# Moving the last four column tiles of the first shift vector from matmuls to VectorE row reductions inside the first value-projection loop

A Trainium2 kernel in Tile, reviewed for correctness before it was run.

## The reference

~~~python
import jax, jax.numpy as jnp
from jax import lax
import numpy as np
D_MODEL = 2048
BATCH = 1
SEQ = 512
DEPTH = 1
CTX_LEN = 256
GRID_W = 64
D_MIX = D_MODEL
GLA_HEADS = 4
GLA_DK = 128
GLA_DV = 256
GLA_KW = GLA_HEADS * GLA_DK
GLA_VW = GLA_HEADS * GLA_DV
GATE_RANK = 16
GATE_NORM = 16.0
CHUNK = 64
CONV_W = D_MIX - GLA_VW
CONV_K = 3
FFN_HIDDEN = -(-8 * D_MODEL // (3 * 256)) * 256
IN_COLS = 2 * GLA_KW + 2 * GLA_VW + 2 * GATE_RANK + 3 * CONV_W
EPS = 1e-6
kernel_name = "hymba_style_gla_shortconv_flow_block"
def rmsnorm(x, g):
    x32 = x.astype(jnp.float32)
    y = x32 * lax.rsqrt(jnp.mean(x32 * x32, axis=-1, keepdims=True) + EPS)
    return y.astype(x.dtype) * g
def modulate(h, shift, scale):
    return h * (1.0 + scale) + shift
def split_proj(p):
    sizes = [GLA_KW, GLA_KW, GLA_VW, GLA_VW, GATE_RANK, GATE_RANK, CONV_W, CONV_W, CONV_W]
    idx = np.cumsum(sizes)[:-1].tolist()
    return jnp.split(p, idx, axis=-1)
def gla_chunked(q, k, v, log_a, s0):
    b_, n, h, _ = q.shape
    dv = v.shape[-1]
    nc = n // CHUNK
    def blk(t):
        return t.reshape(b_, nc, CHUNK, h, t.shape[-1]).transpose(0, 3, 1, 2, 4)
    q, k, v, log_a = blk(q), blk(k), blk(v), blk(log_a)
    cum = jnp.cumsum(log_a, axis=3)
    last = cum[:, :, :, -1:, :]
    q_e = q * jnp.exp(cum)
    k_e = k * jnp.exp(-cum)
    tri = jnp.tril(jnp.ones((CHUNK, CHUNK), dtype=bool))
    scores = jnp.where(tri, jnp.einsum('bhnid,bhnjd->bhnij', q_e, k_e), 0.0)
    o_intra = jnp.einsum('bhnij,bhnjv->bhniv', scores, v)
    ds = jnp.einsum('bhnjd,bhnjv->bhndv', k * jnp.exp(last - cum), v)
    decay = jnp.exp(last[:, :, :, 0, :])
    def step(s, inp):
        d, u = inp
        return d[..., None] * s + u, s
    s_final, s_prev = lax.scan(step, s0, (jnp.moveaxis(decay, 2, 0), jnp.moveaxis(ds, 2, 0)))
    s_prev = jnp.moveaxis(s_prev, 0, 2)
    o = o_intra + jnp.einsum('bhnid,bhndv->bhniv', q_e, s_prev)
    return o.transpose(0, 2, 3, 1, 4).reshape(b_, n, h, dv), s_final
def gla_bidir(q, k, v, la_f, la_b, s0_f, s0_b):
    o_f, s_f = gla_chunked(q, k, v, la_f, s0_f)
    flip = lambda t: jnp.flip(t, axis=1)
    o_b, s_b = gla_chunked(flip(q), flip(k), flip(v), flip(la_b), s0_b)
    return o_f + flip(o_b), s_f, s_b
def gla_inputs(q, k, v, lf, lb, w_gf, b_gf, w_gb, b_gb):
    b_, n = q.shape[:2]
    heads = lambda t, d: t.reshape(b_, n, GLA_HEADS, d).astype(jnp.float32)
    qh = heads(q, GLA_DK) * (GLA_DK ** -0.5)
    kh = heads(k, GLA_DK)
    vh = heads(v, GLA_DV)
    la_f = heads(jax.nn.log_sigmoid((lf @ w_gf + b_gf).astype(jnp.float32)) / GATE_NORM, GLA_DK)
    la_b = heads(jax.nn.log_sigmoid((lb @ w_gb + b_gb).astype(jnp.float32)) / GATE_NORM, GLA_DK)
    return qh, kh, vh, la_f, la_b
def conv_grid(u, w):
    b_, n, ch = u.shape
    rows = n // GRID_W
    gp = jnp.pad(u.reshape(b_, rows, GRID_W, ch), ((0, 0), (0, 0), (CONV_K // 2, CONV_K // 2), (0, 0)))
    y = sum(w[j] * gp[:, :, j:j + GRID_W] for j in range(CONV_K))
    return y.reshape(b_, n, ch)
def conv_seq(u, w):
    n = u.shape[1]
    up = jnp.pad(u, ((0, 0), (CONV_K // 2, CONV_K // 2), (0, 0)))
    return sum(w[j] * up[:, j:j + n] for j in range(CONV_K))
def mix_output(o_gla, g, cb, cc, cx, conv_fn, conv_w, gla_g, w_out):
    b_, n = g.shape[:2]
    o32 = o_gla * lax.rsqrt(jnp.mean(o_gla * o_gla, axis=-1, keepdims=True) + EPS)
    o = (o32.astype(g.dtype) * gla_g).reshape(b_, n, GLA_VW) * jax.nn.silu(g)
    y_conv = cb * conv_fn(cc * cx, conv_w)
    return jnp.concatenate([o, y_conv], axis=-1) @ w_out
def swiglu(h, wg, wu, wd):
    return (jax.nn.silu(h @ wg) * (h @ wu)) @ wd
def setup_inputs(seed: int = 0) -> dict:
    key = jax.random.key(seed)
    ks = jax.random.split(key, 24)
    nrm = lambda k, shape, s: jax.random.normal(k, shape, jnp.float32) * s
    D, L = D_MODEL, DEPTH
    return {
        "x": nrm(ks[0], (BATCH, SEQ, D), 1.0),
        "c": nrm(ks[1], (BATCH, D), 1.0),
        "ctx": nrm(ks[2], (BATCH, CTX_LEN, D), 1.0),
        "c_ctx": nrm(ks[3], (D,), 1.0),
        "w_mod": nrm(ks[4], (L, D, 6 * D), 0.5 * D ** -0.5),
        "b_mod": nrm(ks[5], (L, 6 * D), 0.01),
        "norm1_g": 1.0 + nrm(ks[6], (L, D), 0.05),
        "norm2_g": 1.0 + nrm(ks[7], (L, D), 0.05),
        "w_in": nrm(ks[8], (L, D, IN_COLS), D ** -0.5),
        "w_gate_f": nrm(ks[9], (L, GATE_RANK, GLA_KW), GATE_RANK ** -0.5),
        "b_gate_f": nrm(ks[10], (L, GLA_KW), 0.1),
        "w_gate_b": nrm(ks[11], (L, GATE_RANK, GLA_KW), GATE_RANK ** -0.5),
        "b_gate_b": nrm(ks[12], (L, GLA_KW), 0.1),
        "gla_norm_g": 1.0 + nrm(ks[13], (L, GLA_DV), 0.05),
        "conv_w": nrm(ks[14], (L, CONV_K, CONV_W), CONV_K ** -0.5),
        "w_out": nrm(ks[15], (L, D_MIX, D), D_MIX ** -0.5),
        "w_ffn_gate": nrm(ks[16], (L, D, FFN_HIDDEN), D ** -0.5),
        "w_ffn_up": nrm(ks[17], (L, D, FFN_HIDDEN), D ** -0.5),
        "w_ffn_down": nrm(ks[18], (L, FFN_HIDDEN, D), FFN_HIDDEN ** -0.5),
        "final_g": 1.0 + nrm(ks[19], (D,), 0.05),
    }
def reference(x, c, ctx, c_ctx, w_mod, b_mod, norm1_g, norm2_g, w_in, w_gate_f, b_gate_f,
              w_gate_b, b_gate_b, gla_norm_g, conv_w, w_out, w_ffn_gate, w_ffn_up, w_ffn_down,
              final_g):
    b_ = x.shape[0]
    for i in range(DEPTH):
        mx = jax.nn.silu(c) @ w_mod[i] + b_mod[i]
        mc = jax.nn.silu(c_ctx) @ w_mod[i] + b_mod[i]
        sh1, sc1, gt1, sh2, sc2, gt2 = [t[:, None, :] for t in jnp.split(mx, 6, axis=-1)]
        sh1c, sc1c, gt1c, sh2c, sc2c, gt2c = jnp.split(mc, 6, axis=-1)
        hc = modulate(rmsnorm(ctx, norm1_g[i]), sh1c, sc1c)
        qc, kc, vc, gc, lfc, lbc, cbc, ccc, cxc = split_proj(hc @ w_in[i])
        qh, kh, vh, la_f, la_b = gla_inputs(qc, kc, vc, lfc, lbc, w_gate_f[i], b_gate_f[i],
                                             w_gate_b[i], b_gate_b[i])
        s0 = jnp.zeros((b_, GLA_HEADS, GLA_DK, GLA_DV), jnp.float32)
        o_c, s_f, s_b = gla_bidir(qh, kh, vh, la_f, la_b, s0, s0)
        hx = modulate(rmsnorm(x, norm1_g[i]), sh1, sc1)
        q, k, v, g, lf, lb, cb, cc, cx = split_proj(hx @ w_in[i])
        qh, kh, vh, la_f, la_b = gla_inputs(q, k, v, lf, lb, w_gate_f[i], b_gate_f[i],
                                             w_gate_b[i], b_gate_b[i])
        o_x, _, _ = gla_bidir(qh, kh, vh, la_f, la_b, s_f, s_b)
        mix = mix_output(o_x, g, cb, cc, cx, conv_grid, conv_w[i], gla_norm_g[i], w_out[i])
        x_next = x + gt1 * mix
        h2 = modulate(rmsnorm(x_next, norm2_g[i]), sh2, sc2)
        x_next = x_next + gt2 * swiglu(h2, w_ffn_gate[i], w_ffn_up[i], w_ffn_down[i])
        if i < DEPTH - 1:
            mix_c = mix_output(o_c, gc, cbc, ccc, cxc, conv_seq, conv_w[i], gla_norm_g[i], w_out[i])
            ctx = ctx + gt1c * mix_c
            h2c = modulate(rmsnorm(ctx, norm2_g[i]), sh2c, sc2c)
            ctx = ctx + gt2c * swiglu(h2c, w_ffn_gate[i], w_ffn_up[i], w_ffn_down[i])
        x = x_next
    return rmsnorm(x, final_g)
_drawn_inputs = setup_inputs
def setup_inputs(seed=0):
    import zlib
    import numpy as np
    out = dict(_drawn_inputs(seed))
    spreads = {}
    factors = {'ctx': 3.25,
     'c_ctx': 4.959,
     'b_mod': 3.826,
     'norm2_g': 3.762,
     'w_gate_f': 3.641,
     'b_gate_f': 8.0,
     'w_gate_b': 3.18,
     'b_gate_b': 8.0,
     'gla_norm_g': 7.403}
    for name, (base, spread) in spreads.items():
        noise = np.random.default_rng([zlib.crc32(name.encode()), seed]).standard_normal(out[name].shape)
        drawn = base * np.exp(spread * noise) if base else spread * noise
        out[name] = __import__('jax').numpy.asarray(drawn.astype(out[name].dtype))
    for name, factor in factors.items():
        out[name] = (out[name] * factor).astype(out[name].dtype)
    return out
~~~

## The kernel before

This version passed the check below.

Parts that the change does not touch are left out, as marked.

~~~python
from contextlib import ExitStack
import concourse.bass as bass
import concourse.tile as tile
from concourse import mybir
from concourse._compat import with_exitstack
F32 = mybir.dt.float32
F32R = mybir.dt.float32r
U8 = mybir.dt.uint8
AF = mybir.ActivationFunctionType
ALU = mybir.AluOpType
P = 128
D = 2048
KD = D // P
SEQ = 512
CTX = 256
NX = SEQ // P
NCT = CTX // P
HEADS = 4
DK = 128
DV = 256
CHUNK = 64
GRID_W = 64
CONV_T = 8
FFN = 5632
HT = FFN // P
HALF = SEQ // 2
NB = 512
NBD = D // NB
NPU = FFN // NB
GROUPS = (8, 8, 6)
MIX1, MIX2 = (8, 9, 10, 11, 0, 1, 2, 3), (12, 13, 4, 5, 14, 15, 6, 7)
EPS = 1e-6
GATE_NORM = 16.0
QSCALE = DK ** -0.5
C_G1, C_G2, C_BMOD, C_GLA, C_CONV = 0, 16, 32, 128, 130
NCOLS = 154
B_ID, B_ONE = range(2)
B_TRIF, B_TRIB, B_SUFF, B_SUFB, B_MF, B_MB, B_ONE16, B_SELX, B_SELC = range(9)
NID, NBLK = 2, 9
S_SEL, S_QUAD = 0, 2
NSM = 34
@with_exitstack
def tile_hybrid_block(
    ctx: ExitStack,
    tc: tile.TileContext,
    xT, cT, xr, ccol, crow, fgrow, cid, cst, sm, cols, gates,
    wsc, wsh, wm2, wk, wv, wl, wq, wg, wc, wo, wu, wd,
    out,
):
    nc = tc.nc
    ALL = slice(None)
    cpool = ctx.enter_context(tc.tile_pool(name="cpool", bufs=1))
    wpool = ctx.enter_context(tc.tile_pool(name="wpool", bufs=1))
    xpool = ctx.enter_context(tc.tile_pool(name="xpool", bufs=24))
    es_ps = ExitStack()
    pspool = es_ps.enter_context(tc.tile_pool(name="pspool", bufs=1, space=bass.MemoryType.PSUM))
    es_ep = ExitStack()
    epool = es_ep.enter_context(tc.tile_pool(name="epool", bufs=1, side="right"))
    es_hc = ExitStack()
    hcpool = es_hc.enter_context(tc.tile_pool(name="hcpool", bufs=1, side="right"))
    def big(dtype=F32):
        return xpool.tile([P, SEQ], dtype, tag="t", name="big")
    def hbig(dtype=F32, name="hbig"):
        return xpool.tile([P, SEQ], dtype, tag="h", name=name, bufs=32)
    def bank(name="bank"):
        return pspool.tile([P, 512], F32, tag="g", name=name, bufs=5)
    def abank(name="abank"):
        return pspool.tile([P, 512], F32, tag="a", name=name, bufs=3)
    def banks6():
        return [abank("acc6") for _ in range(3)] + [bank("acc6") for _ in range(3)]
    def mm(o, l, r, start, stop):
        nc.tensor.matmul(o, l, r, start=start, stop=stop, skip_group_check=True)
    def mm3(o, l, r, start, stop):
        mm(o, l[1], r[0], start, False)
        mm(o, l[0], r[1], False, False)
        mm(o, l[0], r[0], False, stop)
    def sl(pair, *idx):
        return pair[0][idx], pair[1][idx]
    def split(hi, lo, src, eng=None):
        nc.scalar.copy(hi, src)
        (eng or nc.vector).tensor_tensor(lo, src, hi, op=ALU.subtract)
    def split_scaled(hi, lo, src, scale):
        nc.scalar.activation(hi, src, AF.Copy, scale=scale)
        nc.vector.scalar_tensor_tensor(lo, src, scale, hi.bitcast(F32), op0=ALU.mult, op1=ALU.subtract)
    def split_shifted(hi, lo, src, shift):
        nc.scalar.activation(hi, src, AF.Identity, bias=shift)
        nc.vector.scalar_tensor_tensor(lo, src, shift, hi.bitcast(F32), op0=ALU.add, op1=ALU.subtract)
    def load_raw(src):
        n = src.shape[-1]
        r = wpool.tile([P, 1024], F32, tag="raw", name="raw", bufs=4)
        nc.sync.dma_start(r[:, :n], src)
        return r[:, :n]
    def load_w(src, k, eng=None):
        r = load_raw(src)
        n = r.shape[-1]
        hi = wpool.tile([P, 1024], F32R, tag="whi", name="whi", bufs=3)
        lo = wpool.tile([P, 1024], F32R, tag="wlo", name="wlo", bufs=3)
# ... lines 98 to 102 left out
    def col(i):
        return colt[:, i : i + 1]
    def rsqrt_of_sum(pool, s, scale, n):
        ms = pool.tile([P, n], F32, tag="rs_m", name="rs_m", bufs=2)
        t = pool.tile([P, n], F32, tag="rs_t", name="rs_t", bufs=2)
        r = pool.tile([P, n], F32, tag="rs_r", name="rs_r", bufs=2)
        nc.vector.tensor_scalar(ms, s, scale, EPS, op0=ALU.mult, op1=ALU.add)
        nc.scalar.activation(t, ms, AF.Sqrt)
        nc.vector.reciprocal(r, t)
        nc.vector.tensor_tensor(t, r, r, op=ALU.mult)
        nc.vector.tensor_tensor(t, t, ms, op=ALU.mult)
        nc.vector.tensor_scalar(t, t, -0.5, 1.5, op0=ALU.mult, op1=ALU.add)
        nc.vector.tensor_tensor(r, r, t, op=ALU.mult)
        return r
    def row_bcast(ps, pool, r):
        for tt in range(r.shape[-1]):
            dg = pool.tile([P, P], F32, tag="rb_d", name="rb_d", bufs=2)
            nc.vector.tensor_scalar(dg, ident, r[:, tt : tt + 1], None, op0=ALU.mult)
            mm(tok(ps, tt), ones, dg, tt == 0, True)
    cidt = cpool.tile([P, NID, P], F32, name="cidt")
    smt = cpool.tile([P, NSM], F32, name="smt")
    colt = cpool.tile([P, NCOLS], F32, name="colt")
    modacc = cpool.tile([P, 64, 2], F32, name="modacc")
    modv = cpool.tile([P, 64], F32, name="modv")
    gsc2 = cpool.tile([P, KD], F32, name="gsc2")
    cbc = epool.tile([P, D], F32, name="cbc")
    cstt = epool.tile([P, NBLK, P], F32, name="cstt")
    gatet = hcpool.tile([33, 2, 512], F32, name="gatet")
    lfT = hcpool.tile([33, SEQ + CTX], F32, name="lfT")
    maskt = epool.tile([P, 2, SEQ], U8, name="maskt")
# ... lines 133 to 135 left out
    ccolt = hcpool.tile([P, KD, 2], F32, name="ccolt")
    silsh = hcpool.tile([P, 2, KD, 32], F32, tag="lg", name="silsh")
    sil, shs = silsh[:, 0], silsh[:, 1]
    bsc1 = hcpool.tile([P, KD], F32, name="bsc1")
    nc.sync.dma_start(ccolt, ccol)
    nc.vector.memset(sil, 0.0)
    nc.gpsimd.memset(shs, 0.0)
    nc.scalar.activation(sil[:, 0, 2:4], sil[:, 0, 2:4], AF.Silu)
    nc.scalar.activation(sil[:, :, 0:2], ccolt, AF.Silu)
    def mod_cols(src, c0, n):
        pm = bank("pm")
        w = n * P
        nk = SEQ // w
        for k0 in range(0, KD, nk):
            r = big().rearrange("p (k n) -> p k n", n=w)
            nc.sync.dma_start(r, src[k0 : k0 + nk, :, c0 * P : c0 * P + w].rearrange("k p n -> p k n"))
            for kk in range(nk):
                k = k0 + kk
                j = 32 * (k % 4)
                mm(pm[j : j + 32, :w], sil[:, k, :], r[:, kk, :], k < 4, k >= 12)
        if src is wsc and c0 == 0:
            nc.sync.dma_start(smt, sm)
            nc.sync.dma_start(colt, cols)
            nc.vector.tensor_scalar(bsc1, colt[:, C_BMOD + KD : C_BMOD + 2 * KD], 1.0, None, op0=ALU.add)
            wk0.append(load_w(wk[0], 2))
        tm = hcpool.tile([P, 512], F32, tag="tm", name="tm", bufs=1)
        nc.scalar.copy(tm[:, :w], pm[:, :w])
# ... lines 163 to 166 left out
    hx, hc, wk0 = [], [], []
    saccx, saccc = big(), big()[:, :CTX]
    sc_at, sc_n = {0: 1, 1: 1, 2: 2, 4: 2, 6: 2, 8: 2, 10: 2, 12: 2, 14: 2}, {}
    def scaled_chunk(i):
        if i in sc_at:
            pcs = mod_cols(wsc, i, sc_at[i])
            for c in range(sc_at[i]):
                gx = hcpool.tile([P, 2], F32, tag="gx", name="gx", bufs=4)
                nc.vector.tensor_scalar(gx, pcs[:, 2 * c : 2 * c + 2], bsc1[:, i + c : i + c + 1], col(C_G1 + i + c),
                                        op0=ALU.add, op1=ALU.mult)
                sc_n[i + c] = gx
        gx = sc_n[i]
        xt = big()
        nc.sync.dma_start(xt, xT[:, i, :])
        ct = big()[:, :CTX]
        nc.sync.dma_start(ct, cT[:, i, :])
        for n, src, acc, dst, q in ((SEQ, xt, saccx, hx, 0), (CTX, ct, saccc, hc, 1)):
            if q == 0:
                if i % 2:
                    both = wpool.tile([P, 2, n], F32R, tag="ch", name="hhl", bufs=8)
# ... lines 187 to 196 left out
            else:
                sq = hcpool.tile([P, n], F32, tag=f"sq{q}", name="sq", bufs=2)
                nc.scalar.activation(sq, src, AF.Square)
                nc.gpsimd.tensor_tensor(acc, acc, sq, op=ALU.add)
    accs = banks6()
    acck, accc = accs[:HEADS], accs[HEADS:]
    scaled_chunk(0)
    for i in range(KD):
        if i % 2 == 0:
            wkp = load_w(wk[i // 2], 2) if i else wk0[0]
        if i + 1 < KD:
            scaled_chunk(i + 1)
        for h in range(HEADS):
            mm3(acck[h], sl(wkp, ALL, i % 2, slice(h * P, h * P + P)), hx[i], i == 0, i == KD - 1)
        for tt in range(NCT):
            mm3(accc[tt], sl(hc[i], ALL, slice(tt * P, tt * P + P)), sl(wkp, ALL, i % 2), i == 0, i == KD - 1)
    nc.sync.dma_start(cidt, cid)
    nc.sync.dma_start(cstt, cst)
    nc.sync.dma_start(gatet, gates)
    for d in range(2):
        for tt in range(NX):
            nc.gpsimd.tensor_copy(maskt[:, d, tt * P : tt * P + P], cstt[:, B_MF + d, :])
    kT, kc = [], []
    for h in range(HEADS):
        kT.append(big())
        (nc.scalar.copy if h % 2 else nc.vector.tensor_copy)(kT[h], acck[h])
    for tt in range(NCT):
        kc.append(big())
        (nc.scalar.copy if tt % 2 else nc.vector.tensor_copy)(kc[tt], accc[tt])
    pss = bank("pss")
    for tt in range(NX):
        mm(pss[:, tt : tt + 1], tok(saccx, tt), onecol, tt == 0, True)
    for tt in range(NCT):
        mm(pss[:, NX + tt : NX + tt + 1], tok(saccc, tt), onecol, False, True)
    r6 = rsqrt_of_sum(hcpool, pss[:, : NX + NCT], 1.0 / D, NX + NCT)
    rbx, rbc = big(), big()[:, :CTX]
    for dst, r in ((rbx, r6[:, :NX]), (rbc, r6[:, NX:])):
        pr = bank("pr")
        row_bcast(pr, hcpool, r)
        nc.scalar.copy(dst, pr[:, : dst.shape[-1]])
    wlt = big()
    wl3 = wlt.rearrange("p (k n) -> p k n", n=32)
    vx = [[None, None] for _ in range(HEADS)]
    vc = [[None, None] for _ in range(NCT)]
    hraw = {}
    def shift_chunk(i):
        for n, h, rb, q in ((SEQ, hx[i], rbx, 0), (CTX, hc[i], rbc, 1)):
            t = big() if q == 0 else hcpool.tile([P, n], F32, tag="sq1", name="ht", bufs=2)
            nc.gpsimd.tensor_tensor(t, h[0].bitcast(F32), h[1].bitcast(F32), op=ALU.add)
            nc.vector.tensor_tensor(t, t, rb, op=ALU.mult)
            sh = shs[:, i, q : q + 1]
            if q == 0:
                nc.vector.tensor_scalar(t, t, sh, None, op0=ALU.add)
                split(h[0], h[1], t)
                hraw[i] = t
            else:
                split_shifted(h[0], h[1], t, sh)
    def stat(i, tt):
        if tt < NX:
            return sl(hx[i], ALL, slice(tt * P, tt * P + P))
        return sl(hc[i], ALL, slice((tt - NX) * P, (tt - NX) * P + P))
    def lf_part(pl, g):
        for j in range(4):
            mm(pl[32 * j : 32 * j + 32, :], wl3[:, 4 * g + j, :], hraw[4 * g + j], g == 0, g == 3)
    def lf_finish(pl, a, n):
        t = hcpool.tile([P, SEQ], F32, tag="lfs", name="lfs", bufs=1)
        nc.scalar.copy(t[:, :n], pl[:, :n])
        ps = bank("ps")
        mm(ps[:32, :n], smt[:, S_QUAD : S_QUAD + 32], t[:, :n], True, True)
        nc.scalar.copy(lfT[:32, a : a + n], ps[:32, :n])
    nc.sync.dma_start(wlt, wl.rearrange("p k n -> p (k n)"))
    nc.vector.memset(lfT[32:33, :], 1.0)
    accv = banks6()
    pl = bank("pl")
    for i in range(KD):
        if i % 2 == 0:
            wvp = load_w(wv[0, i // 2], 2)
        for tt in range(NX + NCT):
            mm3(accv[tt], stat(i, tt), sl(wvp, ALL, i % 2), i == 0, i == KD - 1)
        if i % 4 == 3:
            pcs = mod_cols(wsh, i - 3, 4)
            for c in range(4):
                nc.vector.tensor_scalar(shs[:, i - 3 + c, 0:2], pcs[:, 2 * c : 2 * c + 2], col(C_BMOD + i - 3 + c),
                                        None, op0=ALU.add)
        if i >= 4:
            shift_chunk(i - 4)
        if i in (8, 12):
            lf_part(pl, i // 4 - 2)
    for tt in range(NX):
        for hh in range(2):
            if tt % 2 == 0:
                vx[hh][tt // 2] = xpool.tile([P, 2, DV], F32, tag="t", name="vx")
            nc.scalar.activation(vx[hh][tt // 2][:, tt % 2, :], accv[tt][:, hh * DV : hh * DV + DV], AF.Copy,
                                 scale=r6[:, tt : tt + 1])
    for tt in range(NCT):
        vc[tt][0] = big()
        nc.vector.tensor_scalar(vc[tt][0], accv[NX + tt], r6[:, NX + tt : NX + tt + 1], None, op0=ALU.mult)
    for h in range(HEADS):
        nc.vector.tensor_tensor(kT[h], kT[h], rbx, op=ALU.mult)
    nc.sync.dma_start(cbc, crow.partition_broadcast(P))
    nc.scalar.activation(cbc, cbc, AF.Silu)
    nmod, owed = [0], [0.0]
    pend, behind, unit = [], [0], []
    def mod_some(n, last):
        owed[0] += 2 * n
        while owed[0] >= 1 and (pend or nmod[0] < 2 * last):
            owed[0] -= 1
            if nmod[0] < 2 * last:
                j, hf = divmod(nmod[0], 2)
                src = wm2[j][:, hf * 1024 : hf * 1024 + 1024]
                if behind[0] and nmod[0] % 3:
                    w = gp.tile([P, 1024], F32, tag="wm", name="wm", bufs=2)
                    nc.gpsimd.tensor_copy(w[:, 0:1], unit[0])
                    nc.gpsimd.dma_start(w, src)
                elif behind[0]:
                    w = wpool.tile([P, 1024], F32, tag="raw", name="raw", bufs=4)
                    nc.gpsimd.tensor_copy(w[:, 0:1], unit[0])
                    nc.gpsimd.dma_start(w, src)
                else:
                    w = load_raw(src)
                pend.append((j, hf, w))
                nmod[0] += 1
                if len(pend) <= behind[0]:
                    continue
            j, hf, w = pend.pop(0)
            nc.vector.tensor_tensor_reduce(
                out=w, in0=w, in1=cbc[:, hf * 1024 : hf * 1024 + 1024], scale=1.0, scalar=0.0,
                op0=ALU.mult, op1=ALU.add, accum_out=modacc[:, j, hf : hf + 1])
    MOD_STEP = 0.85
    def mod_finish(a, b):
        nc.vector.tensor_tensor(modv[:, a:b], modacc[:, a:b, 0], modacc[:, a:b, 1], op=ALU.add)
        nc.vector.tensor_tensor(modv[:, a:b], modv[:, a:b], colt[:, C_BMOD + 32 + a : C_BMOD + 32 + b], op=ALU.add)
    def shares(i):
        if i == 0:
            sh_t["pl"] = bank("pl")
        pl, j = sh_t["pl"], 32 * (i % 4)
        for part in range(2):
            mm(pl[j : j + 32, :CTX], wl3[:, i, :], hc[i][part].bitcast(F32), i < 4 and part == 0, i >= 12 and part == 1)
        if i % 8 == 0:
            sh_t["pb"] = bank("pb")
        pb = sh_t["pb"]
        w = load_raw((wk if i < 8 else wv[0])[i % 8]).rearrange("p (k n) -> p k n", k=2)
        for kk in range(2):
            k = 2 * (i % 8) + kk
            jj = 32 * (k % 4)
            mm(pb[jj : jj + 32, :], shs[:, k, :], w[:, kk, :], k < 4, k >= 12)
        if i % 8 == 7:
            t = hcpool.tile([P, SEQ], F32, tag="lfs", name="bs", bufs=1)
# ... lines 345 to 347 left out
            if i < 8:
                for tt in range(NCT):
                    nc.vector.scalar_tensor_tensor(kc[tt], kc[tt], r6[:, NX + tt : NX + tt + 1], pbc,
                                                   op0=ALU.mult, op1=ALU.add)
                pbk = bank("pbk")
                for h in range(HEADS):
                    mm(pbk[:, 2 * h : 2 * h + 2], tok(t, h), selt, h == 0, True)
                bk = hcpool.tile([P, 8], F32, name="bk")
                nc.vector.tensor_copy(bk, pbk[:, :8])
                for h in range(HEADS):
                    nc.vector.tensor_scalar(kT[h], kT[h], bk[:, 2 * h : 2 * h + 1], None, op0=ALU.add)
            else:
                for tt in range(NCT):
                    nc.vector.tensor_tensor(vc[tt][0], vc[tt][0], pbc, op=ALU.add)
                pbx = bank("pbx")
                mm(pbx, cstt[:, B_SELX, :], t, True, True)
                for hh in range(2):
                    for t2 in range(2):
                        for u in range(2):
                            v = vx[hh][t2][:, u, :]
                            nc.vector.tensor_tensor(v, v, pbx[:, hh * DV : hh * DV + DV], op=ALU.add)
    sh_t = {}
    accv = banks6()
    for i in range(KD):
        if i % 2 == 0:
            wvp = load_w(wv[1, i // 2], 2)
        for tt in range(NX + NCT):
            mm3(accv[tt], stat(i, tt), sl(wvp, ALL, i % 2), i == 0, i == KD - 1)
        if i < 4:
            shift_chunk(KD - 4 + i)
        if i == 1:
            lf_part(pl, 2)
# ... lines 380 to 385 left out
    for tt in range(NX):
        for hh in range(2):
            if tt % 2 == 0:
                vx[2 + hh][tt // 2] = xpool.tile([P, 2, DV], F32, tag="t", name="vx")
            nc.scalar.copy(vx[2 + hh][tt // 2][:, tt % 2, :], accv[tt][:, hh * DV : hh * DV + DV])
    for tt in range(NCT):
        vc[tt][1] = big()
        nc.vector.tensor_copy(vc[tt][1], accv[NX + tt])
    lf_finish(sh_t["pl"], SEQ, CTX)
    def log_gates(pool, tag, pzs, las):
        t = pool.tile([P, 2, 512], F32, tag=tag, name="lg")
        for i in range(2):
            nc.scalar.activation(t[:, i, :], pzs[i], AF.Abs)
        nc.scalar.activation(t, t, AF.Exp, scale=-1.0)
        nc.scalar.activation(t, t, AF.Ln, bias=onecol)
        for i in range(2):
            nc.vector.scalar_tensor_tensor(las[i], pzs[i], 0.0, t[:, i, :], op0=ALU.min, op1=ALU.subtract)
    def proj_units(acc, wsrc, x, units=(0, 1), part=ALL):
        for n, u in enumerate(units):
            w = load_w(wsrc[u], 8)
            unit[:] = [w[0][:, 0, 0:1].bitcast(F32)]
            for k in range(8):
                mm3(acc[:, part], sl(w, ALL, k), sl(x[8 * u + k], ALL, part), n == 0 and k == 0, n == 1 and k == 7)
            yield
    S0 = []
    q_t = {}
    def do_q(h):
        acc = abank("acc")
        yield from proj_units(acc, wq[h], hx)
        q_t[h] = big()
        nc.scalar.activation(q_t[h], acc, AF.Copy, scale=QSCALE)
    def do_ctx():
        las, kds = [], [[], []]
        for d in range(2):
            pzs = [bank("pzs") for _ in range(NCT)]
            for tt in range(NCT):
                mm(pzs[tt], lfT[:, SEQ + tt * P : SEQ + tt * P + P], gatet[:, d, :], True, True)
            las.append([big() for _ in range(NCT)])
            log_gates(hcpool, "lg", pzs, las[d])
            yield
        for d in range(2):
            for tt in range(NCT):
# ... lines 428 to 433 left out
                e = hcpool.tile([P, 512], F32, tag=tag, name="kdc", bufs=bufs)
# ... lines 435 to 438 left out
        S0[:] = [xpool.tile([P, 2, DV], F32, tag="t", name="s0") for h in range(HEADS)]
        for d in range(2):
            for hp in range(2):
                pz = bank("pz")
                for hh in range(2):
                    h = 2 * hp + hh
                    for tt in range(NCT):
                        mm(pz[:, hh * DV : hh * DV + DV], tok(kds[d][tt], h), vc[tt][hp][:, hh * DV : hh * DV + DV],
                           hh == 0 and tt == 0, tt == 1)
                for hh in range(2):
                    nc.any.tensor_copy(S0[2 * hp + hh][:, d, :], pz[:, hh * DV : hh * DV + DV])
            yield
    mix = [None] * 16
    def do_g(h):
        for vh in range(2):
            acc = abank("acc")
            yield from proj_units(acc, wg[2 * h + vh], hx)
            t = big()
            nc.scalar.activation(t, acc, AF.Silu)
            mix[2 * h + vh] = t
    def weave(stages, fill):
# ... lines 460 to 466 left out
    for d in range(2):
        t = hbig()
        nc.gpsimd.memset(t, 0.0)
        msk.append(t)
    las = [[hbig() for tt in range(NX)] for d in range(2)]
# ... lines 472 to 478 left out
    def do_gla(h):
# ... lines 480 to 486 left out
        for d in range(2):
# ... lines 488 to 495 left out
            dc = gp.tile([P, 2, NX], F32, tag=f"dec{d}", name="dc")
# ... lines 497 to 524 left out
        S = [S0[h][:, 0, :], S0[h][:, 1, :]]
        for step in range(NX):
            tts = (step, NX - 1 - step)
            smid = []
            for d in range(2):
                t = gp.tile([P, DV], F32, tag=f"sm{d}", name="sm", bufs=2)
                nc.scalar.activation(t, S[d], AF.Copy, scale=dec[d][:, 0, tts[d] : tts[d] + 1])
                smid.append(t)
            if step < NX - 1:
# ... lines 534 to 536 left out
                for d in range(2):
                    sn = gp.tile([P, DV], F32, tag=f"s{d}", name="sn", bufs=2)
# ... lines 539 to 546 left out
        on = gp.tile([P, NX, DV], F32, tag="on", name="on")
        ss = gp.tile([P, NX], F32, tag="ss", name="ss")
# ... lines 549 to 584 left out
    gp = es_g.enter_context(tc.tile_pool(name="gp", bufs=1, side="right"))
# ... lines 586 to 599 left out
    fpool = ctx.enter_context(tc.tile_pool(name="fpool", bufs=1, side="right", reuse_waits="tile"))
    es_ps.close()
    ps2 = ctx.enter_context(tc.tile_pool(name="ps2", bufs=8, space=bass.MemoryType.PSUM, reuse_waits="tile"))
    ctx.enter_context(tc.manual_schedule(engines={mybir.EngineType.SP}))
    A11, S1, S2, S4, S3, A12, A22, A21 = range(8)
    def bank8(name="bank8"):
        return ps2.tile([P, 512], F32, tag="b", name=name)
    def row2k(name):
        return fpool.tile([P, NB], F32, tag="e", name=name, bufs=17)
    def new_a(nk):
        return [[None] * (nk // 2) for _ in range(8)]
    def a_unit(A, i, u, home=None):
        if A[i][u] is None:
            home = home(i, u) if home else "h" if i < 4 else "t"
            if home == "ch":
                both = wpool.tile([P, 2, 2, HALF], F32R, tag="ch", name=f"a{i}", bufs=8)
                A[i][u] = (both[:, 0], both[:, 1])
            else:
                pool, bufs = {"h": (xpool, 32), "t": (xpool, 24), "e": (fpool, 17)}[home]
                A[i][u] = tuple(pool.tile([P, 2, HALF], F32R, tag=home, name=f"a{i}{p}", bufs=bufs) for p in "hl")
# ... lines 620 to 643 left out
    ALL_STEPS = ("1", "5", "63", "7", "24")
    def seven(A, wsrc, nk, after, steps=ALL_STEPS, before={}):
# ... lines 646 to 648 left out
        def held(bl, u):
            r = wpool.tile([P, 2 * NB], F32, tag="ch", name="ch", bufs=8)
            nc.sync.dma_start(r, wsrc(bl, u))
            return r
        def product(i, u, r, acc, first):
            hi = wpool.tile([P, 1024], F32R, tag="whi", name="whi", bufs=3)
            lo = wpool.tile([P, 1024], F32R, tag="wlo", name="wlo", bufs=3)
# ... lines 656 to 725 left out
    def eight(A, wsrc, nk, take, before={}, by_rows=False):
# ... lines 727 to 734 left out
        for c in range(2):
            acc, kept = [[bank8("acc"), bank8("acc")] for _ in range(2)], []
            for kh in range(2):
                for u in range(nu):
                    if (c, kh, u) in before:
                        before[c, kh, u]()
                    hi = wpool.tile([P, 1024], F32R, tag="whi", name="whi", bufs=3)
                    lo = wpool.tile([P, 1024], F32R, tag="wlo", name="wlo", bufs=3)
# ... lines 743 to 763 left out
    A = new_a(16 // 2)
# ... lines 765 to 767 left out
    prep = preparer(A, pieces, lambda: wpool.tile([P, 2 * NB], F32, tag="ch", name="s", bufs=8)[:, :NB],
                    lambda i, u: {A21: "ch", S1: "e" if u < 2 else "t", S3: "t", S4: "t"}.get(i, "h"))
    xn = [[None] * NBD for _ in range(NX)]
    ssq = fpool.tile([P, NX, NBD], F32, name="ssq")
    xnd = tc.dram_tile([NX, P, D], F32, name="xnd")
    def row_scale(ss, tt0, n):
        s = fpool.tile([P, n], F32, tag="ss", name="ss", bufs=2)
        nc.vector.tensor_reduce(s, ss[:, tt0 : tt0 + n, :], axis=mybir.AxisListType.X, op=ALU.add)
        return rsqrt_of_sum(fpool, s, 1.0 / D, n)
    raws, xs = {}, {}
    def norm2_scale(hf):
        r = row_scale(ssq, 2 * hf, 2)
        for d in range(NBD):
            for t in range(2):
# ... lines 782 to 784 left out
                else:
                    nc.scalar.activation(xs[2 * hf + t, d], xn[2 * hf + t][d], AF.Copy, scale=r[:, t : t + 1])
    def norm2_back(hf, units):
        for u in units:
            pt = bank8("pt")
# ... lines 790 to 844 left out
    A = A2
# ... lines 846 to 859 left out
    def back_part(j, part):
        pts = back_state[j]
        tt = nc.vector.tensor_tensor
        def put(i, src):
            hi, lo = (fpool.tile([P, SEQ], F32R, tag="e", name=f"o{p}", bufs=17) for p in "hl")
# ... lines 865 to 886 left out
    for j in range(NPU):
        got = acts[j] = [None] * NX
        ups = {}
        def take(tt, c, t, acc):
            if c == 1:
                ups[tt] = t
            elif t is None:
                got[tt] = row2k("g21")
                nc.scalar.activation(got[tt], acc, AF.Silu)
            else:
                got[tt] = t
                nc.scalar.activation(t, t, AF.Silu)
            if tt in ups and got[tt] is not None:
                nc.vector.tensor_tensor(got[tt], got[tt], ups[tt], op=ALU.mult)
        if j == 0:
# ... lines 902 to 904 left out
        else:
            steps = ALL_STEPS
            before = {"5": lambda: back(j - 1), "63": lambda: back_part(j - 1, 0), "7": lambda: back_part(j - 1, 1)}
        seven(A, lambda b, u: wu[j, b, u], 8, sums(take), steps, before)
    y = [[row2k("y") for _ in range(NBD)] for _ in range(NX)]
    ssf = fpool.tile([P, NX, NBD], F32, name="ssf")
# ... lines 911 to 913 left out
    def load_ops(g, *ops):
        if g == len(GROUPS):
            return
        for i in ops:
            for u in range(nus[g]):
                for n, part in enumerate(a_unit(Ad[g], i, u)):
                    nc.sync.dma_start(part.bitcast(F32), opd[sum(nus[:g]) + u][i, n])
    load_ops(0, A11, S1)
    for g, nk in enumerate(GROUPS):
        A, nu = Ad[g], nus[g]
        last = g == len(GROUPS) - 1
        if last:
            gt2b = [bcast(gt2d, d, hbig()) for d in range(NBD)]
            fgb = [bcast(fgrow, d, hbig()) for d in range(NBD)]
        for p in range(NBD // 2):
            def before_63():
                if p == 0 and g == 0:
                    back_part(NPU - 1, 0)
                if p:
                    load_ops(g + 1, A11)
            def before_5():
                if p == 0 and g == 0:
                    load_ops(g, S2, S4)
                    back(NPU - 1)
            before = {"5": before_5, "63": before_63}
            if p == 0:
                before["63", nu - 1] = lambda: load_ops(g, S3)
                before["7", 0] = lambda: load_ops(g, A12, A22, *((A21,) if last else ()))
            if p == 0 and g == 0:
                before["7"] = lambda: back_part(NPU - 1, 1)
            if p and not last:
                before["7"] = lambda: load_ops(g + 1, S1)
                before["24"] = lambda: load_ops(g + 1, S2, S4)
            def upd(tt0, c, new):
                def f(acc):
                    for t in range(2):
                        o = y[tt0 + t][2 * p + c]
                        if g == 0 and new:
                            nc.scalar.copy(o, acc[t])
                        else:
                            nc.vector.tensor_tensor(o, o, acc[t], op=ALU.add)
                return f
            def residual(tt, d):
                o, x = y[tt][d], big()
                nc.sync.dma_start(x, xnd[tt, :, d * NB : d * NB + NB])
                nc.vector.tensor_tensor(o, o, gt2b[d], op=ALU.mult)
                nc.vector.tensor_tensor(o, o, x, op=ALU.add)
                return x
            def finish_block(tt, d):
                o = y[tt][d]
                nc.scalar.activation(residual(tt, d), o, AF.Square, accum_out=ssf[:, tt, d : d + 1])
                nc.vector.tensor_tensor(o, o, fgb[d], op=ALU.mult)
            def finish(tt, c, _, acc):
                d = 2 * p + c
                o = y[tt][d]
                if c == 0:
                    nc.vector.tensor_tensor(o, o, acc, op=ALU.add)
                    finish_block(tt, d)
                    return
                t = row2k("g21")
                nc.vector.tensor_tensor(t, acc, gt2b[d], op=ALU.mult)
                nc.vector.tensor_tensor(o, o, t, op=ALU.add)
                nc.scalar.activation(acc, o, AF.Square, accum_out=ssf[:, tt, d : d + 1])
                nc.vector.tensor_tensor(t, o, fgb[d], op=ALU.mult)
                r = row_scale(ssf, tt, 1)
                for n, (dd, o) in enumerate(((0, y[tt][0]), (1, y[tt][1]), (2, y[tt][2]), (d, t))):
                    if n % 2:
                        nc.vector.tensor_scalar(o, o, r[:, 0:1], None, op0=ALU.mult)
                    else:
                        nc.scalar.activation(o, o, AF.Copy, scale=r[:, 0:1])
                    (nc.sync if n < 2 else nc.gpsimd).dma_start(out[tt, :, dd * NB : dd * NB + NB], o)
            if last and p:
                todo = [(finish_block, tt, d) for d in range(2 * p) for tt in range(NX)]
                ahead = [(residual, tt, 2 * p + 1) for tt in range(NX)]
                before = {}
                for n in range(2 * nu):
                    some = (todo[n * 2 : n * 2 + 2] if n < 4 else []) + (ahead if n == 2 * nu - 1 else [])
                    before[0, n // nu, n % nu] = lambda some=some: [f(*a) for f, *a in some]
                eight(A, lambda b, u: wd[w0 + b * nu + u], nk, finish, before, True)
                break
            seven(A, lambda b, u: wd[w0 + b * nu + u], nk, {
                "u1": upd(0, 0, True), "v": upd(2, 1, True), "u2": upd(0, 1, True), "c12": upd(0, 1, False),
                "u3": upd(2, 1, False), "c11": upd(0, 0, False), "c21": upd(2, 0, g == 0)}, ALL_STEPS, before)
            w0 += 4 * nu
def _constants(np):
# ... lines 999 to 1001 left out
    h = P // 2
    cid = np.zeros((P, NID, P), np.float32)
    cid[:, B_ID] = a == b
    cid[:, B_ONE] = 1.0
    blk = np.zeros((P, NBLK, P), np.float32)
    blk[:, B_TRIF] = ((b >= h) & (a >= h) & (a <= b)) * w - ((b < h) & (a > b) & (a < h)) * w
# ... lines 1008 to 1016 left out
    blk[:, B_SELC] = (a % 32 == 1) & (b >= 0)
    sm = np.zeros((P, NSM), np.float32)
    for q in range(2):
        sm[:, S_SEL + q] = i % 32 == q
    sm[:, S_QUAD : S_QUAD + 32] = (a % 32) == np.arange(32)[None, :]
    return cid, blk, sm
def _layout(np, inputs):
    f = lambda n: np.asarray(inputs[n], dtype=np.float32)
    def ktiles(w):
        n = w.shape[1] // P
        return w.reshape(2, 8, P, n, P).transpose(3, 0, 2, 1, 4).reshape(n, 2, P, 1024)
    def kpairs(w):
        return w.reshape(8, 2, P, 512).transpose(0, 2, 1, 3).reshape(8, P, 1024)
    def blocks(w, k1, k2, cols):
        c1, w2, c2 = cols
        cut = lambda m, k, c: m.reshape(-1, P, m.shape[1])[k][:, :, c * NB : c * NB + NB]
        return np.stack([cut(m, k, c).reshape(-1, 2, P, NB).transpose(0, 2, 1, 3).reshape(-1, P, 2 * NB)
                         for k in (k1, k2) for m, c in ((w, c1), (w2, c2))])
    def colmaj(v):
        return v.reshape(-1, P).T
    x, cx, c, cc = f("x")[0], f("ctx")[0], f("c")[0], f("c_ctx")
    w_in, w_mod = f("w_in")[0], f("w_mod")[0]
    cid, blk, sm = _constants(np)
    cols = np.concatenate(
        [colmaj(f("norm1_g")[0]), colmaj(f("norm2_g")[0]), colmaj(f("b_mod")[0]),
         colmaj(f("gla_norm_g")[0])] + [colmaj(f("conv_w")[0][j]) for j in range(3)], axis=1)
    gates = np.zeros((33, 2, 512), np.float32)
    gates[0:16, 0] = f("w_gate_f")[0]
    gates[16:32, 1] = f("w_gate_b")[0]
    gates[32, 0] = f("b_gate_f")[0]
    gates[32, 1] = f("b_gate_b")[0]
    conv = w_in[:, 3104:]
    wo, wfg, wfu, wfd = f("w_out")[0], f("w_ffn_gate")[0], f("w_ffn_up")[0], f("w_ffn_down")[0]
    k1, k2 = list(MIX1), list(MIX2)
    halves = list(range(8)), list(range(8, 16))
    wd, h0 = [], 0
    for n in GROUPS:
        r1, r2 = list(range(h0, h0 + 2 * n, 2)), list(range(h0 + 1, h0 + 2 * n, 2))
        wd += [blocks(wfd, r1, r2, (2 * p, wfd, 2 * p + 1)).reshape(-1, P, 2 * NB) for p in range(NBD // 2)]
        h0 += 2 * n
    wd = np.concatenate(wd)
    return {
        "xT": x.T.reshape(KD, P, SEQ).transpose(1, 0, 2),
        "cT": cx.T.reshape(KD, P, CTX).transpose(1, 0, 2),
        "xr": x.reshape(NX, P, D),
        "ccol": np.stack([colmaj(c), colmaj(cc)], axis=2),
        "crow": c,
        "fgrow": f("final_g")[None],
        "cid": cid, "cst": blk, "sm": sm, "cols": cols, "gates": gates,
        "wsc": w_mod[:, 2048:4096].reshape(KD, P, D),
        "wsh": w_mod[:, 0:2048].reshape(KD, P, D),
        "wm2": w_mod[:, 4096:].T.reshape(64, P, D),
        "wk": kpairs(w_in[:, 512:1024]),
        "wv": np.stack([kpairs(w_in[:, 1024:1536]), kpairs(w_in[:, 1536:2048])]),
        "wl": w_in[:, 3072:3104].reshape(KD, P, 32).transpose(1, 0, 2),
        "wq": ktiles(w_in[:, 0:512]),
        "wg": ktiles(w_in[:, 2048:3072]),
        "wc": np.stack([ktiles(conv[:, j * 1024 : j * 1024 + 1024]) for j in range(3)]),
        "wo": np.stack([blocks(wo, k1, k2, (2 * p, wo, 2 * p + 1)) for p in range(NBD // 2)]),
        "wu": np.stack([blocks(wfg, halves[0], halves[1], (j, wfu, j)) for j in range(NPU)]),
        "wd": wd,
    }
def kernel(**inputs):
    import numpy as np
    import concourse.bacc as bacc
    from concourse.bass_utils import run_bass_kernel_spmd
    nc = bacc.Bacc("TRN2", target_bir_lowering=False, num_devices=1, dynamic_dma_scratch_size=1024)
    arrays, args = {}, []
    for name, a in _layout(np, inputs).items():
        arrays[name] = np.ascontiguousarray(a)
        args.append(nc.dram_tensor(name, a.shape, mybir.dt.from_np(a.dtype), kind="ExternalInput").ap())
    args.append(nc.dram_tensor("out", (NX, P, D), F32, kind="ExternalOutput").ap())
    with tile.TileContext(nc) as tc:
        tile_hybrid_block(tc, *args)
    r = run_bass_kernel_spmd(nc, [arrays], core_ids=[0])
    return np.ascontiguousarray(r.results[0]["out"]).reshape(1, SEQ, D)
~~~

## The change

The shift part of the modulation vector has 16 column tiles, for both the main and the context conditioning. The change takes the last `NT = 4` tiles off TensorE. It stores those weights transposed as `wst`, broadcasts `silu(c)` and `silu(c_ctx)` over the partitions, and forms the dot products with `tensor_tensor_reduce` on VectorE while TensorE runs the first value projection. Eight half-row loads are spread over the loop trips, and `shift_rows_end` adds the partial sums and the bias into `shs` before the next loop needs them.

~~~diff
--- before.py
+++ after.py
@@ -33,8 +33,9 @@
 GATE_NORM = 16.0
 QSCALE = DK ** -0.5
 C_G1, C_G2, C_BMOD, C_GLA, C_CONV = 0, 16, 32, 128, 130
 NCOLS = 154
+NT = 4
 B_ID, B_ONE = range(2)
 B_TRIF, B_TRIB, B_SUFF, B_SUFB, B_MF, B_MB, B_ONE16, B_SELX, B_SELC = range(9)
 NID, NBLK = 2, 9
 S_SEL, S_QUAD = 0, 2
@@ -42,10 +43,10 @@
 @with_exitstack
 def tile_hybrid_block(
     ctx: ExitStack,
     tc: tile.TileContext,
-    xT, cT, xr, ccol, crow, fgrow, cid, cst, sm, cols, gates,
-    wsc, wsh, wm2, wk, wv, wl, wq, wg, wc, wo, wu, wd,
+    xT, cT, xr, ccol, crow, ccrow, fgrow, cid, cst, sm, cols, gates,
+    wsc, wsh, wst, wm2, wk, wv, wl, wq, wg, wc, wo, wu, wd,
     out,
 ):
     nc = tc.nc
     ALL = slice(None)
@@ -263,8 +264,33 @@
         nc.scalar.copy(t[:, :n], pl[:, :n])
         ps = bank("ps")
         mm(ps[:32, :n], smt[:, S_QUAD : S_QUAD + 32], t[:, :n], True, True)
         nc.scalar.copy(lfT[:32, a : a + n], ps[:32, :n])
+    nc.sync.dma_start(cbc, crow.partition_broadcast(P))
+    nc.scalar.activation(cbc, cbc, AF.Silu)
+    ccbc = [big() for _ in range(4)]
+    for q in range(4):
+        nc.sync.dma_start(ccbc[q], ccrow[q * 512 : q * 512 + 512].partition_broadcast(P))
+        nc.scalar.activation(ccbc[q], ccbc[q], AF.Silu)
+    waste = big()
+    accx = hcpool.tile([P, NT, 2], F32, name="accx")
+    accc = hcpool.tile([P, NT, 4], F32, name="accc")
+    def shift_rows(n, hf, unit):
+        w = wpool.tile([P, 1024], F32, tag="raw", name="raw", bufs=4)
+        nc.gpsimd.tensor_copy(w[:, 0:1], unit[0][:, 0, 0:1].bitcast(F32))
+        nc.gpsimd.dma_start(w, wst[n, :, hf * 1024 : hf * 1024 + 1024])
+        for q in (2 * hf, 2 * hf + 1):
+            nc.vector.tensor_tensor_reduce(
+                out=waste, in0=w[:, q % 2 * 512 : q % 2 * 512 + 512], in1=ccbc[q], scale=1.0, scalar=0.0,
+                op0=ALU.mult, op1=ALU.add, accum_out=accc[:, n, q : q + 1])
+        nc.vector.tensor_tensor_reduce(
+            out=w, in0=w, in1=cbc[:, hf * 1024 : hf * 1024 + 1024], scale=1.0, scalar=0.0,
+            op0=ALU.mult, op1=ALU.add, accum_out=accx[:, n, hf : hf + 1])
+    def shift_rows_end():
+        for q, acc in enumerate((accx, accc)):
+            s = hcpool.tile([P, NT], F32, name=f"sr{q}")
+            nc.vector.tensor_reduce(s, acc, axis=mybir.AxisListType.X, op=ALU.add)
+            nc.vector.tensor_tensor(shs[:, KD - NT :, q], s, colt[:, C_BMOD + KD - NT : C_BMOD + KD], op=ALU.add)
     nc.sync.dma_start(wlt, wl.rearrange("p k n -> p (k n)"))
     nc.vector.memset(lfT[32:33, :], 1.0)
     accv = banks6()
     pl = bank("pl")
@@ -272,9 +298,13 @@
         if i % 2 == 0:
             wvp = load_w(wv[0, i // 2], 2)
         for tt in range(NX + NCT):
             mm3(accv[tt], stat(i, tt), sl(wvp, ALL, i % 2), i == 0, i == KD - 1)
-        if i % 4 == 3:
+        if i >= 4 and i % 3 < 2 and i // 3 - 1 < NT:
+            shift_rows(i // 3 - 1, i % 3, wvp)
+        if i == KD - 1:
+            shift_rows_end()
+        if i % 4 == 3 and i < KD - NT:
             pcs = mod_cols(wsh, i - 3, 4)
             for c in range(4):
                 nc.vector.tensor_scalar(shs[:, i - 3 + c, 0:2], pcs[:, 2 * c : 2 * c + 2], col(C_BMOD + i - 3 + c),
                                         None, op0=ALU.add)
@@ -292,10 +322,8 @@
         vc[tt][0] = big()
         nc.vector.tensor_scalar(vc[tt][0], accv[NX + tt], r6[:, NX + tt : NX + tt + 1], None, op0=ALU.mult)
     for h in range(HEADS):
         nc.vector.tensor_tensor(kT[h], kT[h], rbx, op=ALU.mult)
-    nc.sync.dma_start(cbc, crow.partition_broadcast(P))
-    nc.scalar.activation(cbc, cbc, AF.Silu)
     nmod, owed = [0], [0.0]
     pend, behind, unit = [], [0], []
     def mod_some(n, last):
         owed[0] += 2 * n
@@ -1059,13 +1087,14 @@
         "xT": x.T.reshape(KD, P, SEQ).transpose(1, 0, 2),
         "cT": cx.T.reshape(KD, P, CTX).transpose(1, 0, 2),
         "xr": x.reshape(NX, P, D),
         "ccol": np.stack([colmaj(c), colmaj(cc)], axis=2),
-        "crow": c,
+        "crow": c, "ccrow": cc,
         "fgrow": f("final_g")[None],
         "cid": cid, "cst": blk, "sm": sm, "cols": cols, "gates": gates,
         "wsc": w_mod[:, 2048:4096].reshape(KD, P, D),
-        "wsh": w_mod[:, 0:2048].reshape(KD, P, D),
+        "wsh": w_mod[:, : 2048 - NT * P].reshape(KD, P, -1),
+        "wst": w_mod[:, 2048 - NT * P : 2048].T.reshape(NT, P, D),
         "wm2": w_mod[:, 4096:].T.reshape(64, P, D),
         "wk": kpairs(w_in[:, 512:1024]),
         "wv": np.stack([kpairs(w_in[:, 1024:1536]), kpairs(w_in[:, 1536:2048])]),
         "wl": w_in[:, 3072:3104].reshape(KD, P, 32).transpose(1, 0, 2),
~~~

## The check

The check is the build for the chip, then a run in the instruction-level simulator with its race detector on. The run must end, and the outputs must be finite and agree with the reference within bounds. The ways it can end:

A. it passes
B. a data race: two accesses to the same memory (SBUF, PSUM or DRAM) that nothing orders, a PSUM bank conflict among them
C. a semaphore race: a wait that different increments can meet, or an increment or clear that is not ordered with a wait and can change what the wait sees
D. deadlock or hang: instructions wait on each other for ever, whether the build finds the cycle, the simulator stops, or the run times out
E. NaN or inf turns up in an output or on the way
F. wrong values: finite, but they differ from the reference by more than the check allows
G. a read of memory that was never written or still holds another tile's data, or an access out of bounds
H. the build refuses the kernel: no space, an operand or instruction that the hardware rules do not allow, or a check of the builder such as low-precision accumulation
I. the chip stops the program with an error

## The review, before the run

**Trip count of the new work (least trust).** The new tiles are `accx` [P, 4, 2] and `accc` [P, 4, 4]. `shift_rows(n, hf, ...)` fills `accx[:, n, hf]` and `accc[:, n, 2*hf : 2*hf+2]`. Full coverage needs eight calls, n = 0..3 with hf = 0, 1.

The guard is `if i >= 4 and i % 3 < 2 and i // 3 - 1 < NT:` with arguments `(i // 3 - 1, i % 3)`. Trip by trip:

- i = 4 gives (0, 1).
- i = 6 gives (1, 0) and i = 7 gives (1, 1).
- i = 9 gives (2, 0) and i = 10 gives (2, 1).
- i = 12 gives (3, 0) and i = 13 gives (3, 1).
- i = 5, 8, 11 and 14 fail `i % 3 < 2`; i = 15 gives n = 4 and fails the last test.

That is seven calls. The pair (0, 0) belongs to i = 3, which `i >= 4` excludes. So `accx[:, 0, 0]` and `accc[:, 0, 0:2]` have no writer: there is no memset, and both are fresh `hcpool` tiles with their own names.

At i = 15, `shift_rows_end` runs `nc.vector.tensor_reduce(s, acc, axis=mybir.AxisListType.X, op=ALU.add)` over the whole of each tile. Dependency tracking finds the writers of the other columns and has nothing to wait for on the missing ones.

The simulator holds NaN in never-written bytes, so `s[:, 0]` becomes NaN for both q. `shs[:, 12, 0:2]` is then NaN. `shift_chunk(12)` in the second value loop adds it to `hx[12]` and `hc[12]`. Tile 12 is a contraction tile of later projections, so NaN spreads to the output. No later line overwrites `shs[:, 12]`, because `mod_cols(wsh, ...)` now runs only for i = 3, 7 and 11.

**Layouts, checked and consistent.**
- `wst` is `w_mod[:, 1536:2048].T` as (4, P, 2048), so row n, p is column tile 12 + n. This matches `shs[:, KD - NT :, q]` and `colt[:, C_BMOD + 12 : C_BMOD + 16]`.
- `wsh` now has 1536 columns, and the remaining `mod_cols` calls reach column 8*128 + 512 = 1536. In bounds.
- `q % 2 * 512` within half `hf` is global offset `q * 512`, which matches `ccbc[q]`.
- The dictionary order crow, ccrow, fgrow and wsc, wsh, wst, wm2 matches the parameter list.

**Ordering.** `w` receives a one-column GpSimd copy, then a DMA, then three VectorE instructions, the last of them in place. All are tracked accesses on one tile, in a pattern `mod_some` already uses. `unit[0][:, 0, 0:1]` matches the [P, 2, 512] form that `sl(wvp, ALL, i % 2)` implies. Moving the `cbc` load earlier is safe, since no earlier use of that tile is shown.

**Slots.** Tag "t" has 24 buffers. In the loop these are live: kT 4, kc 2, rbx, rbc, wlt, at most 5 of `hraw`, 4 of `ccbc`, and `waste`. That is 19, leaving 5 for the streamed `mod_cols` tiles. `ccbc` and `waste` are free after i = 13, before `vx` and `vc` need slots. Tag "raw" rotates four buffers with no circular wait. No deadlock found.

**Space.** The new `hcpool` tiles need about 160 bytes per partition after 32-byte padding. The visible pools come close to the partition limit, and the hidden lines prevent an exact sum. A small chance of refusal remains.

**Names.** Rebinding `accc` is harmless in the visible code, because the context K banks were already copied to `kc`.

**Numerics.** Had all eight calls run, the products and sums would be fp32, with accuracy comparable to the existing `modacc` path.

The cause is a read of never-written bytes. It should surface as NaN, because the simulator fills such memory rather than refusing the read.

A 3%, B 1%, C 1%, D 3%, E 48%, F 2%, G 36%, H 5%, I 1%

Forecast: E

## The result

The version read memory that it had not written, or went out of bounds.

~~~text
RuntimeError: Attempt to read data for sbuf tensor accc_1136 (id: 261) accessed memory that's partially uninitialized
~~~

## The repair

A later version passed the same check. Against the failing version:

~~~diff
--- before.py
+++ after.py
@@ -293,19 +293,19 @@
     nc.sync.dma_start(wlt, wl.rearrange("p k n -> p (k n)"))
     nc.vector.memset(lfT[32:33, :], 1.0)
     accv = banks6()
     pl = bank("pl")
     for i in range(KD):
         if i % 2 == 0:
             wvp = load_w(wv[0, i // 2], 2)
         for tt in range(NX + NCT):
             mm3(accv[tt], stat(i, tt), sl(wvp, ALL, i % 2), i == 0, i == KD - 1)
-        if i >= 4 and i % 3 < 2 and i // 3 - 1 < NT:
+        if i >= 3 and i % 3 < 2 and i // 3 - 1 < NT:
             shift_rows(i // 3 - 1, i % 3, wvp)
         if i == KD - 1:
             shift_rows_end()
         if i % 4 == 3 and i < KD - NT:
             pcs = mod_cols(wsh, i - 3, 4)
             for c in range(4):
                 nc.vector.tensor_scalar(shs[:, i - 3 + c, 0:2], pcs[:, 2 * c : 2 * c + 2], col(C_BMOD + i - 3 + c),
                                         None, op0=ALU.add)
         if i >= 4:
~~~

## Why

**The fault.** `shift_rows(n, hf, unit)` computes one half of one row tile. It writes `accx[:, n, hf : hf + 1]` and the two columns `accc[:, n, q : q + 1]` for `q in (2 * hf, 2 * hf + 1)`. With `NT = 4`, filling both tiles takes eight calls: n = 0 to 3, each with hf = 0 and hf = 1.

The calls come from this guard:

`if i >= 4 and i % 3 < 2 and i // 3 - 1 < NT:`

with arguments `i // 3 - 1` and `i % 3`. Each group of three trips should give two calls, starting at i = 3:

- i = 3 would give (0, 0), but `i >= 4` rejects it.
- i = 4 gives (0, 1).
- i = 6 and 7 give (1, 0) and (1, 1).
- i = 9 and 10 give (2, 0) and (2, 1).
- i = 12 and 13 give (3, 0) and (3, 1).
- i = 5, 8, 11 and 14 fail `i % 3 < 2`, and i = 15 gives n = 4, which fails `< NT`.

That makes seven calls. `accx[:, 0, 0]` and `accc[:, 0, 0:2]` are never written: 1 of 8 columns and 2 of 16. No memset covers them.

At i = 15, `shift_rows_end()` issues this line for each of the two tiles:

`nc.vector.tensor_reduce(s, acc, axis=mybir.AxisListType.X, op=ALU.add)`

It reads the whole tile. For `accc` that is 14 written columns and 2 unwritten ones, which is what the tool calls "partially uninitialized". The message says "sbuf tensor accc_1136". That fits the `hcpool` tile named `accc`. The earlier Python list `accc` holds PSUM banks named `acc6`, so it is not the tensor meant.

**The repair.** One token changes: `i >= 4` becomes `i >= 3`. Trip 3 now issues `shift_rows(0, 0, wvp)`, so all eight calls occur and every column has a writer before the reduction. The lower bound still excludes i = 0 and 1, where n would be -1. `wvp` exists at trip 3, because it is loaded on even trips and trip 2 has run. Nothing else in the printed repair differs.

The repair is a cure and does not merely quiet the checker. The missing call also held the dot products over the first 1024 of 2048 inputs for row tile 0, which is column tile 12 of the shift, for both conditionings. A memset of `accx` and `accc` to zero would presumably satisfy the read check, yet it would leave `shs[:, 12, 0:2]` with half of each sum missing (not run).

**What the evidence does not settle.** In code order the reduction of `accx` comes before that of `accc`, and `accx` has the same kind of hole, yet the message names `accc`. Independent ready work may be reordered. Within a call the `accc` columns are also written before the `accx` column, so the `accc` reduction can become ready first. The schedule is not shown, so this remains a possible reason only. It does not affect the cause, since both tiles miss the columns of the same absent call.

## On a chip

Yes: column tile 12 of the shift would lack half of its dot product and would add whatever bytes lay in the unwritten columns, so `hx[12]` and `hc[12]` would be shifted by wrong amounts. This rests on the code; nothing shown says what unwritten SBUF holds on a chip, and no chip run is shown.

## The review in hindsight

The review found the cause exactly. It counted the trips, got seven calls against eight, and named the pair (0, 0) and the columns `accx[:, 0, 0]` and `accc[:, 0, 0:2]`. It also named the `tensor_reduce` that reads them.

It then forecast E where the result was G. The step that went wrong is "It should surface as NaN, because the simulator fills such memory rather than refusing the read." That assumed the NaN fill is the only guard on unwritten bytes. The run shows that the read itself is refused.

The question of which failure comes first also pointed to G. The reduction over the unwritten columns at i = 15 comes before `shift_chunk(12)` adds any NaN to `hx[12]`. G is by definition a read of memory that was never written, so the review's own account of the events already described G. NaN, on the way or in an output, would have been its consequence.

## What to carry to other kernels

When work is spread over the trips of an existing loop by a guard and index arithmetic, list the pairs that the guard lets through and compare them with the columns that the final reduction reads. A lower bound one too high can drop a whole part without any indexing error. Do not patch such a hole with a memset, because the missing part may also be a missing term of the sum. When a read of unwritten bytes has been found, look first at the read itself, which is where this run stopped, and then at the NaN that might follow from it.
